# A change to a kernel

A Trainium2 kernel in Tile. Each change is traced through the code before it is run; then its result is given, and at the end why.

## The inputs

From the reference program:

~~~python
D_MODEL = 1024
BATCH = 1
SEQ = 1024
DEPTH = 1
N_META = 16
GLA_HEADS = 4
GLA_DK = D_MODEL // 2
GLA_DV = D_MODEL
GLA_DKH = GLA_DK // GLA_HEADS
GLA_DVH = GLA_DV // GLA_HEADS
GLA_RANK = 16
GATE_TAU = 16.0
CHUNK = 64
META_PAD = CHUNK - N_META
CONF_CH = D_MODEL
CONF_K = 31
D_FF = 2816
FFN_K = 3
IN_WIDTHS = (GLA_DK, GLA_DK, GLA_DV, GLA_DV, GLA_RANK, 2 * CONF_CH, D_MODEL, D_MODEL)
N_IN = sum(IN_WIDTHS)
RMS_EPS = 1e-6
LN_EPS = 1e-5
kernel_name = "gla_conformer_gated_hybrid_block"
_drawn_inputs = setup_inputs
def setup_inputs(seed: int = 0) -> dict:
    key = jax.random.key(seed)
    ks = jax.random.split(key, 24)
    nrm = lambda k, shape, s: jax.random.normal(k, shape, jnp.float32) * s
    return {
        "x": nrm(ks[0], (BATCH, SEQ, D_MODEL), 1.0),
        "meta_tokens": nrm(ks[1], (N_META, D_MODEL), 1.0),
        "norm_mix_g": 1.0 + nrm(ks[2], (DEPTH, D_MODEL), 0.02),
        "w_in": nrm(ks[3], (DEPTH, D_MODEL, N_IN), D_MODEL ** -0.5),
        "w_alpha_up": nrm(ks[4], (DEPTH, GLA_RANK, GLA_DK), GLA_RANK ** -0.5),
        "b_alpha": nrm(ks[5], (DEPTH, GLA_DK), 0.1),
        "gla_norm_g": 1.0 + nrm(ks[6], (DEPTH, GLA_DV), 0.02),
        "w_gla_o": nrm(ks[7], (DEPTH, GLA_DV, D_MODEL), GLA_DV ** -0.5),
        "conf_dw_w": nrm(ks[8], (DEPTH, CONF_K, CONF_CH), CONF_K ** -0.5),
        "conf_dw_b": nrm(ks[9], (DEPTH, CONF_CH), 0.02),
        "conf_ln_g": 1.0 + nrm(ks[10], (DEPTH, CONF_CH), 0.02),
        "conf_ln_b": nrm(ks[11], (DEPTH, CONF_CH), 0.02),
        "w_conf_o": nrm(ks[12], (DEPTH, CONF_CH, D_MODEL), CONF_CH ** -0.5),
        "w_out": nrm(ks[13], (DEPTH, D_MODEL, D_MODEL), D_MODEL ** -0.5),
        "norm_ffn_g": 1.0 + nrm(ks[14], (DEPTH, D_MODEL), 0.02),
        "w_up": nrm(ks[15], (DEPTH, D_MODEL, 2 * D_FF), D_MODEL ** -0.5),
        "ffn_dw_w": nrm(ks[16], (DEPTH, FFN_K, D_FF), FFN_K ** -0.5),
        "ffn_dw_b": nrm(ks[17], (DEPTH, D_FF), 0.02),
        "w_down": nrm(ks[18], (DEPTH, D_FF, D_MODEL), D_FF ** -0.5),
        "final_norm_g": 1.0 + nrm(ks[19], (D_MODEL,), 0.02),
    }
def setup_inputs(seed=0):
    import zlib
    import numpy as np
    out = dict(_drawn_inputs(seed))
    spreads = {}
    factors = {'norm_mix_g': 3.497,
     'b_alpha': 3.729,
     'gla_norm_g': 8.0,
     'conf_dw_b': 19.407,
     'conf_ln_g': 59.064,
     'conf_ln_b': 64.0,
     'norm_ffn_g': 12.124,
     'ffn_dw_b': 16.78,
     'final_norm_g': 8.046}
    for name, (base, spread) in spreads.items():
        noise = np.random.default_rng([zlib.crc32(name.encode()), seed]).standard_normal(out[name].shape)
        drawn = base * np.exp(spread * noise) if base else spread * noise
        out[name] = __import__('jax').numpy.asarray(drawn.astype(out[name].dtype))
    for name, factor in factors.items():
        out[name] = (out[name] * factor).astype(out[name].dtype)
    return out
~~~

## The kernel

This version passes the check below. Parts that the changes do not touch are left out, as marked.

~~~python
from collections import deque
from contextlib import ExitStack
import numpy as np
import concourse.bass as bass
import concourse.tile as tile
from concourse import mybir
from concourse.masks import make_identity
F32 = mybir.dt.float32
F32R = mybir.dt.float32r
U8 = mybir.dt.uint8
AF = mybir.ActivationFunctionType
ALU = mybir.AluOpType
P = 128
D = 1024
KT = D // P
SEQ = 1024
META = 16
L = SEQ + META
T0 = META - 2
LQ = L - T0
HEADS = 4
DVH = 256
CH = 128
NCH = SEQ // CH
TAU = 16.0
CONV_K = 31
DFF = 2816
FT = DFF // P
G = 2
RMS_EPS = 1e-6
LN_EPS = 1e-5
# ... lines 32 to 37 stand in the diff
PV = {}
_o = 0
for _n, _w in [("mix_g", KT), ("b_alpha", HEADS), ("gla_g", KT), ("dw_w", KT * CONV_K), ("dw_b", KT),
               ("ln_g", KT), ("ln_b", KT), ("ffn_g", KT), ("fdw_w", FT * 3), ("fdw_b", FT), ("fin_g", KT)]:
    PV[_n] = _o
    _o += _w
NPV = _o
def level_masks():
    m = np.zeros((P, len(FINE), CH), np.float32)
    j, i = np.arange(P)[:, None], np.arange(P)[None, :]
    for n, s in enumerate(FINE):
        m[:, n] = (j // (2 * s) == i // (2 * s)) & (j % (2 * s) < s) & (i % (2 * s) >= s)
    return m.reshape(P, -1)
def build(ctx, tc, xT, w_mix, w_o3, w_up, w_dn, w_au, pvec, masks, outT):
    nc = tc.nc
# ... lines 53 to 79 stand in the diff
    ident = cst.tile([P, P], F32, name="ident")
    make_identity(nc, ident)
    msk = cst.tile([P, len(FINE) * CH], U8, name="msk")
# ... lines 83 to 89 stand in the diff
        return pv[:, PV[name] + i : PV[name] + i + 1]
    epsr = cst.tile([P, 1], F32, name="epsr")
    V.memset(epsr, RMS_EPS)
    epsl = cst.tile([P, 1], F32, name="epsl")
    V.memset(epsl, LN_EPS)
    def exp_ln_tables():
        tc.keep_in_program_order(S.preload_act_table_set("natural_log_exp_and_others"))
    def load_alpha(src):
        with tc.high_priority(offset=4000):
            raw = wraw.tile([P, 1024], F32, tag="raw", name="wr_a")
            hl = wspl.tile([P, 1024], F32R, tag="hi", name="wh_a")
            nc.sync.dma_start(raw, src)
            S.activation(hl, raw, AF.Copy)
# ... lines 103 to 118 stand in the diff
        if wlo is None:
            for k, (wk, (hi, lo)) in enumerate(pairs):
                PE.matmul(out, whi[:, wk], hi[:, c0:c1], start=k == 0, stop=False)
                PE.matmul(out, whi[:, wk], lo[:, c0:c1], start=False, stop=k == n - 1)
            return
        for k, (wk, (hi, lo)) in enumerate(pairs):
# ... lines 125 to 130 stand in the diff
        for c0, n in chunks:
            pt = psum()
            mm3(pt[:, :n], whi, wlo, pairs, (off + c0, off + c0 + n))
            evac(pt[:, :n], c0, n)
            tick()
    def blocks_by_chunk(items, act):
        ws = [next_w() for _ in items]
        for c in range(len(items[0][0])):
            for (whi, wlo), (chunks, off, evac) in zip(ws, items):
                c0, n = chunks[c]
                pairs = [(slice(k * P, (k + 1) * P), act[k]) for k in range(KT)]
                pt = psum()
                mm3(pt[:, :n], whi, wlo, pairs, (off + c0, off + c0 + n))
                evac(pt[:, :n], c0, n)
    def split(src, hi, lo, eng=None):
        S.activation(hi, src, AF.Copy)
        (eng or V).tensor_tensor(lo, src, hi.bitcast(F32), op=ALU.subtract)
    def rsqrt_from(pt, out, n, eps, tmp):
        ms, a, _ = tmp
        V.tensor_scalar(ms, pt, eps, None, op0=ALU.add)
        S.activation(a, ms, AF.Ln)
        S.activation(a, a, AF.Exp, scale=-0.5)
        V.tensor_tensor(out, a, a, op=ALU.mult)
        V.scalar_tensor_tensor(out, out, -0.5, ms, op0=ALU.mult, op1=ALU.mult)
        V.scalar_tensor_tensor(out, out, 1.5, a, op0=ALU.add, op1=ALU.mult)
    def chunk_tmps(n):
        return [tmp512()[:, :n] for i in range(2)] + [None]
    conv_q, gla_q, ln_q = deque(), deque(), deque()
    rate = {"conv": 0.0, "gla": 0.0, "ln": 0.0, "conv_due": 0.0, "gla_due": 0.0, "ln_due": 0.0}
    def step(q):
        while q:
            if next(q[0], None) is not None:
# ... lines 163 to 173 left out
    exp_ln_tables()
    xs = [slot(nm="x") for _ in range(KT)]
    u = [(slot(F32R, "uh"), slot(F32R, "ul")) for _ in range(KT)]
    for ci, (c0, n) in enumerate(CHUNKS_S):
        with tc.high_priority(offset=0 if ci else 20000):
            for k in range(KT):
                nc.sync.dma_start(xs[k][:, c0 : c0 + n], xT[k, :, c0 : c0 + n])
        if ci == 0:
            nc.scalar.dma_start(pv, pvec)
    wraw_a = slot(nm="wau")
    nc.scalar.dma_start(wraw_a[:, :512], w_au)
    S.activation(wau, wraw_a[:, :512], AF.Copy)
    V.tensor_tensor(wau[64:80, :], wraw_a[64:80, :512], wau[64:80, :].bitcast(F32), op=ALU.subtract)
    mraw = slot(nm="mraw")
    nc.scalar.dma_start(mraw[:, : len(FINE) * CH], masks)
    V.tensor_copy(msk, mraw[:, : len(FINE) * CH])
    V.tensor_scalar(nba, pv[:, PV["b_alpha"] : PV["b_alpha"] + HEADS], -1.0, None, op0=ALU.mult)
    for c0, n in CHUNKS_S:
        pt = psumg()
        for k in range(0, KT, 2):
            xa, xb = (xs[k + e][:, c0 : c0 + n] for e in range(2))
            sa, sb = tmp512(), tmp512()
            S.activation(sa[:, :n], xa, AF.Square)
            V.tensor_tensor(sb[:, :n], xb, xb, op=ALU.mult)
            V.tensor_tensor(sa[:, :n], sa[:, :n], sb[:, :n], op=ALU.add)
            PE.matmul(pt[:, :n], ones, sa[:, :n], start=(k == 0), stop=(k == KT - 2))
        rs = tmp512()
        rsqrt_from(pt[:, :n], rs[:, :n], n, RMS_EPS, chunk_tmps(n))
        for k in range(KT):
            xc = xs[k][:, c0 : c0 + n]
            V.scalar_tensor_tensor(xc, xc, pcol("mix_g", k), rs[:, :n], op0=ALU.mult, op1=ALU.mult)
            split(xc, u[k][0][:, c0 : c0 + n], u[k][1][:, c0 : c0 + n], PO if k % 2 else V)
    NB_A, NB_Q, NB_K, NB_V, NB_R, NB_C1, NB_C2, NB_G, NB_H = 0, 1, 5, 9, 17, 25, 33, 41, 49
    order = [NB_A]
    for h in range(HEADS):
        order += [NB_Q + h, NB_K + h, NB_V + 2 * h, NB_V + 2 * h + 1]
        for i in (2 * h, 2 * h + 1):
            order += [NB_C2 + i, NB_C1 + i]
        if h:
# ... lines 213 to 232 stand in the diff
    og_d = [dr.tile([P, LQ], F32, name=f"og_d{i}") for i in range(KT)]
    gg_d = [dr.tile([P, LQ], F32, name=f"gg_d{i}") for i in range(KT)]
    gc_d = [dr.tile([P, LQ], F32, name=f"gc_d{i}") for i in range(KT)]
    a_sb = slot(F32R, "a")
    def ev_a(pt, c0, n):
        sl = slice(c0, c0 + n)
        S.activation(a_sb[:, sl], pt, AF.Copy)
        V.tensor_tensor(a_sb[32:48, sl], pt[32:48], a_sb[32:48, sl].bitcast(F32), op=ALU.subtract)
    def copy_ev(dst, scale=1.0):
        return lambda pt, c0, n: S.activation(dst[:, c0 : c0 + n], pt, AF.Copy, scale=scale)
    q, k = slot(nm="q"), slot(nm="k")
    blocks_by_chunk([(CHUNKS_S, 0, ev_a), ([(max(a - T0, 0), n - (0 if a else T0)) for a, n in CHUNKS_S], T0,
                                           copy_ev(q, float(P) ** -0.5)), (CHUNKS_S, 0, copy_ev(k))], u)
    def log_alpha(h):
        r = slot(nm="r")
        l = slot(nm="l")
        nb = slot(nm="nb")
        for c0, n in CHUNKS_L:
            pt = psumg()
            PE.matmul(pt[:, :n], wau[:, h * P : (h + 1) * P], a_sb[:, c0 : c0 + n], start=True, stop=True)
            S.activation(r[:, c0 : c0 + n], pt[:, :n], AF.Relu, bias=nba[:, h : h + 1], scale=-1.0)
            S.activation(l[:, c0 : c0 + n], pt[:, :n], AF.Abs, bias=pcol("b_alpha", h))
        S.activation(l[:, :L], l[:, :L], AF.Exp, scale=-1.0)
        S.activation(l[:, :L], l[:, :L], AF.Ln, bias=1.0)
        for c0, n in [(0, META)] + [(META + i * CH, CH) for i in range(NCH)]:
            V.tensor_tensor_scan(nb[:, c0 : c0 + n], r[:, c0 : c0 + n], l[:, c0 : c0 + n], initial=0.0,
                                 op0=ALU.add, op1=ALU.add)
        return nb
    ysum = slot(nm="ysum")
    def conv(i, c):
        y = slot(nm="y")
        V.tensor_scalar(y[:, :LQ], c[:, 0:LQ], pcol("dw_w", i * CONV_K), pcol("dw_b", i), op0=ALU.mult, op1=ALU.add)
        yield 1
        for j in range(1, CONV_K):
            V.scalar_tensor_tensor(y[:, :LQ], c[:, j : j + LQ], pcol("dw_w", i * CONV_K + j), y[:, :LQ],
                                   op0=ALU.mult, op1=ALU.add)
            yield 1
        nc.sync.dma_start(y_d[i], y[:, :LQ])
        if i == 0:
            PO.tensor_copy(ysum[:, :LQ], y[:, :LQ])
        else:
            PO.tensor_tensor(ysum[:, :LQ], ysum[:, :LQ], y[:, :LQ], op=ALU.add)
        yield 1
    def c_pair(i):
        sg = slot(nm="sg")
        c = slot(nm="c")
        PO.memset(c[:, 0:META], 0.0)
        block(next_w(), u, CHUNKS_L, 0,
              lambda pt, c0, n: S.activation(sg[:, c0 : c0 + n], pt, AF.Sigmoid))
        block(next_w(), u, CHUNKS_L, 0,
              lambda pt, c0, n: V.tensor_tensor(c[:, META + c0 : META + c0 + n], pt, sg[:, c0 : c0 + n], op=ALU.mult))
        conv_q.append(conv(i, c))
    def gla(h, q, k, vt):
        nb = log_alpha(h)
        yield 1
        kx = k[:, META : META + SEQ]
        qx = q[:, 1 : 1 + SEQ]
        nx = nb[:, META : META + SEQ]
        np_ = nb[:, META - 1 : META - 1 + SEQ]
        vtok = [slot(nm="vt"), slot(nm="vt")]
        vmeta = small([16, DVH], "vmeta", bufs=1)
        pt = psumg()
# ... lines 295 to 352 left out
        def level(s):
# ... lines 354 to 357 left out
            E = slot(nm="E")
            Ev = E[:, :SEQ].rearrange("p (b t) -> p b t", t=2 * s)
            ref = nv[:, :, s - 1 : s].broadcast_to([P, SEQ // (2 * s), s])
            V.tensor_tensor(Ev[:, :, 0:s], ref, nv[:, :, 0:s], op=ALU.subtract)
            PO.tensor_tensor(Ev[:, :, s : 2 * s], pv_[:, :, s : 2 * s], ref, op=ALU.subtract)
            S.activation(E[:, :SEQ], E[:, :SEQ], AF.Exp, scale=-1.0 / TAU)
            V.tensor_tensor(Ev[:, :, 0:s], Ev[:, :, 0:s], kv[:, :, 0:s], op=ALU.mult)
            PO.tensor_tensor(Ev[:, :, s : 2 * s], Ev[:, :, s : 2 * s], qv[:, :, s : 2 * s], op=ALU.mult)
            return E
        Pc = Pt.rearrange("p (c t) -> p c t", t=CH)
        for s in BANDS:
            X = level(s)
            yield 1
            pt = psumg()
            w = NCH * s
            for c in range(NCH):
                for b in range(64 // s):
                    t0 = c * CH + 2 * s * b
                    PE.matmul(pt[2 * s * b : 2 * s * b + s, c * s : (c + 1) * s], X[:, t0 : t0 + s],
                              X[:, t0 + s : t0 + 2 * s], start=True, stop=True)
            for b in range(64 // s):
                p0 = 2 * s * b
                src = pt[p0 : p0 + s, :w].rearrange("p (c t) -> p c t", t=s)
                dst = Pc[p0 : p0 + s, :, p0 + s : p0 + 2 * s]
                if b % 2:
                    S.activation(dst, src, AF.Copy)
                else:
                    V.tensor_copy(dst, src)
            yield 1
        for n, s in enumerate(FINE):
            if s > 1:
                X = level(s)
                yield 1
# ... lines 391 to 393 left out
            for c4 in range(2):
                pt = psumg()
                for e in range(4):
                    sl = slice((c4 * 4 + e) * CH, (c4 * 4 + e + 1) * CH)
                    PE.matmul(pt[:, e * CH : (e + 1) * CH], lt[:, sl], rt[:, sl], start=True, stop=True)
                mk = msk[:, n * CH : (n + 1) * CH].rearrange("p (b t) -> p b t", t=2 * s)[:, :, s : 2 * s]
                for e in range(4):
                    sl = slice((c4 * 4 + e) * CH, (c4 * 4 + e + 1) * CH)
                    V.copy_predicated(
                        Pt[:, sl].rearrange("p (b t) -> p b t", t=2 * s)[:, :, s : 2 * s], mk,
                        pt[:, e * CH : (e + 1) * CH].rearrange("p (b t) -> p b t", t=2 * s)[:, :, s : 2 * s])
                yield 1
        o = [slot(nm="o"), slot(nm="o")]
        for c in range(NCH):
            op = psumg()
            PE.matmul(op[:, :DVH], qd[:, c * CH : (c + 1) * CH], st, start=True, stop=False)
            PE.matmul(op[:, :DVH], Pt[:, c * CH : (c + 1) * CH], vc(c), start=False, stop=True)
            kv_ps = psumg()
            PE.matmul(kv_ps[:, :DVH], kdT[:, c * CH : (c + 1) * CH], vc(c), start=True, stop=True)
            st2 = small([P, DVH], "st", bufs=3)
            V.scalar_tensor_tensor(st2, st, dec[:, c : c + 1], kv_ps[:, :DVH], op0=ALU.mult, op1=ALU.add)
# ... lines 415 to 428 stand in the diff
        V.tensor_scalar(rst, ss, 1.0 / DVH, RMS_EPS, op0=ALU.mult, op1=ALU.add)
        PO.tensor_tensor(rst, rst, nhalf[:, : NCH + 1], op=ALU.pow)
        for c in range(NCH):
            oc = o[c // 4][:, (c % 4) * DVH : (c % 4 + 1) * DVH]
            V.tensor_scalar(oc, oc, rst[:, c : c + 1], None, op0=ALU.mult)
        V.tensor_scalar(om, om, rst[:2, NCH : NCH + 1], None, op0=ALU.mult)
        yield 1
        for d in range(2):
            og = slot(nm="og")
            gcol = pcol("gla_g", 2 * h + d)
            pt = psumg()
            PE.transpose(pt[:, 0:2], om[:, d * P : (d + 1) * P], ident[:2, :2])
            S.activation(og[:, 0 : LQ : LQ - 1], pt[:, 0:2], AF.Copy, scale=gcol)
            for c4 in range(2):
                pt = psumg()
                for e in range(4):
                    PE.transpose(pt[:, e * P : (e + 1) * P], o[c4][:, e * DVH + d * P : e * DVH + (d + 1) * P], ident)
                S.activation(og[:, 1 + c4 * 512 : 1 + c4 * 512 + 512], pt, AF.Copy, scale=gcol)
            ogs[2 * h + d] = og
            yield 1
    ogs = {}
    def r_block(i):
        og = ogs.pop(i)
        sr = slot(nm="sr")
        def ev(pt, c0, n):
            sl = slice(c0, c0 + n)
            S.activation(sr[:, sl], pt, AF.Silu)
            PO.tensor_tensor(og[:, sl], og[:, sl], sr[:, sl], op=ALU.mult)
        block(next_w(), u, CHUNKS_Q, T0, ev)
        nc.sync.dma_start(og_d[i], og[:, :LQ])
    rate["conv"], rate["gla"] = 2.2, 1.4
    for h in range(HEADS):
        vt = [slot(nm="vT"), slot(nm="vT")]
        if h:
            q, k = slot(nm="q"), slot(nm="k")
            block(next_w(), u, CHUNKS_Q, T0, copy_ev(q, float(P) ** -0.5))
            block(next_w(), u, CHUNKS_L, 0, copy_ev(k))
        for d in range(2):
            block(next_w(), u, CHUNKS_L, 0, copy_ev(vt[d]))
# ... lines 468 to 473 left out
        gla_q.append(gla(h, q, k, vt))
    ys = [None] * KT
    def layer_norm():
        for i in range(KT):
            ys[i] = slot(nm="yr")
            nc.sync.dma_start(ys[i][:, :LQ], y_d[i])
        m = slot(nm="mean")
        for c0, n in CHUNKS_Q:
            pt = psumg()
            PE.matmul(pt[:, :n], ones, ysum[:, c0 : c0 + n], start=True, stop=True)
            S.activation(m[:, c0 : c0 + n], pt[:, :n], AF.Copy)
        yield 1
        sums = [slot(nm="s2a"), slot(nm="s2b")]
        for i in range(KT):
            V.tensor_tensor(ys[i][:, :LQ], ys[i][:, :LQ], m[:, :LQ], op=ALU.subtract)
            acc = sums[i % 2]
            if i < 2:
                S.activation(acc[:, :LQ], ys[i][:, :LQ], AF.Square)
            else:
                q2 = slot(nm="q2")
                S.activation(q2[:, :LQ], ys[i][:, :LQ], AF.Square)
                (V if i % 2 else PO).tensor_tensor(acc[:, :LQ], acc[:, :LQ], q2[:, :LQ], op=ALU.add)
            yield 1
        exp_ln_tables()
        for c0, n in CHUNKS_Q:
            pt = psumg()
            PE.matmul(pt[:, :n], ones, sums[0][:, c0 : c0 + n], start=True, stop=False)
            PE.matmul(pt[:, :n], ones, sums[1][:, c0 : c0 + n], start=False, stop=True)
            rsqrt_from(pt[:, :n], m[:, c0 : c0 + n], n, LN_EPS, chunk_tmps(n))
            yield 1
        for i in range(KT):
            V.tensor_tensor(ys[i][:, :LQ], ys[i][:, :LQ], m[:, :LQ], op=ALU.mult)
            S.activation(ys[i][:, :LQ], ys[i][:, :LQ], AF.Silu, bias=pcol("ln_b", i), scale=pcol("ln_g", i))
            yield 1
    def gate_block(dst):
        t = slot(nm="gate")
        block(next_w(), u, CHUNKS_Q, T0,
              lambda pt, c0, n: S.activation(t[:, c0 : c0 + n], pt, AF.Sigmoid))
        nc.sync.dma_start(dst, t[:, :LQ])
    def reload(src, nm):
        t = slot(nm=nm)
        nc.sync.dma_start(t[:, :LQ], src)
        return t
    def split_all(raws):
        out = [(slot(F32R, "sh"), slot(F32R, "sl")) for _ in raws]
        for c0, n in CHUNKS_Q:
            for raw, (hi, lo) in zip(raws, out):
                split(raw[:, c0 : c0 + n], hi[:, c0 : c0 + n], lo[:, c0 : c0 + n])
        return out
    for i in range(KT):
        gate_block(gg_d[i])
    drain(gla_q)
    for i in (6, 7):
        r_block(i)
    drain(conv_q)
    ln_q.append(layer_norm())
    rate["ln"] = 1.1
    for i in range(KT):
        if i == KT - 1:
            drain(ln_q)
            ogr = [reload(og_d[j], "ogr") for j in range(KT)]
        gate_block(gc_d[i])
    ogp = split_all(ogr)
    br = []
    for i in range(KT):
        gg = reload(gg_d[i], "gg")
        block(next_w(), ogp, CHUNKS_Q, 0,
# ... lines 541 to 667 stand in the diff
def kernel(**inputs):
    import concourse.bacc as bacc
    from concourse.bass_utils import run_bass_kernel_spmd
    a = {k: np.asarray(v) for k, v in inputs.items()}
    f = lambda n: a[n][0]
    xT = np.concatenate([a["meta_tokens"], a["x"][0]], axis=0).T.reshape(KT, P, L)
    w_in = f("w_in")
    wa = np.zeros((D, P), w_in.dtype)
    w_au = np.zeros((P, 512), w_in.dtype)
    for p in range(0, P, 32):
        wa[:, p : p + 16] = w_in[:, 3072:3088]
        w_au[p : p + 16] = f("w_alpha_up")
# ... lines 680 to 686 stand in the diff
        cols(f("norm_mix_g")), cols(f("b_alpha")), cols(f("gla_norm_g")), taps(f("conf_dw_w")), cols(f("conf_dw_b")),
        cols(f("conf_ln_g")), cols(f("conf_ln_b")), cols(f("norm_ffn_g")), taps(f("ffn_dw_w")), cols(f("ffn_dw_b")),
        cols(a["final_norm_g"])], axis=1)
    arrays = {"xT": xT, "w_mix": w_mix, "w_o3": w_o3, "w_up": w_up, "w_dn": w_dn, "w_au": w_au,
              "pvec": pvec, "masks": level_masks()}
    arrays = {k: np.ascontiguousarray(v) for k, v in arrays.items()}
    nc = bacc.Bacc("TRN2", target_bir_lowering=False, num_devices=1)
    args = [nc.dram_tensor(f"in_{k}", v.shape, mybir.dt.from_np(v.dtype), kind="ExternalInput").ap()
            for k, v in arrays.items()]
    outT = nc.dram_tensor("outT", (KT, P, SEQ), F32, kind="ExternalOutput").ap()
    with tile.TileContext(nc) as tc, ExitStack() as ctx:
        build(ctx, tc, *args, outT)
    r = run_bass_kernel_spmd(nc, [{f"in_{k}": v for k, v in arrays.items()}], core_ids=[0])
    got = np.asarray(r.results[0]["outT"])
    return np.ascontiguousarray(got.reshape(D, SEQ).T).reshape(1, SEQ, D)
~~~

## The check

Each version is built for the chip and then run in the instruction-level simulator with its race detector on. The run must end, and the outputs must be finite and agree with the reference within bounds. A version can fail by a data race, a semaphore race, a deadlock, NaN or inf, wrong values, a read of memory that it has not written, or a refusal by the build. The simulator fills memory that was never written with NaN and refuses most reads of bytes that still belong to an earlier tile. Tile gives a tile its slot at its first write; tiles of one tag take their slots in the order in which the code first writes them, while other ready work may be reordered; a deadlock over slots is found when the kernel is built.

## Change 1, to the kernel above

~~~diff
--- before.py
+++ after.py
@@ -32,6 +32,10 @@
 SLOT = 1056
 CHUNKS_S = [(0, 256), (256, 392), (648, 392)]
 CHUNKS_L = [(0, 348), (348, 346), (694, 346)]
+HT = 516
+QT = HT // 2
+HEADS_UP = 3
+CHUNKS_H = [(0, QT), (QT, QT), (HT, QT), (HT + QT, LQ - HT - QT)]
 CHUNKS_Q = [(0, 342), (342, 342), (684, 342)]
 BANDS = [64, 32, 16]
 FINE = [8, 4, 2, 1]
@@ -53,27 +57,37 @@
     V, S, PO, PE = nc.vector, nc.scalar, nc.gpsimd, nc.tensor
     cst = ctx.enter_context(tc.tile_pool(name="cst", bufs=1))
     slots = ctx.enter_context(tc.tile_pool(name="slots", bufs=35))
-    wraw = ctx.enter_context(tc.tile_pool(name="wraw", bufs=2))
+    wraw = ctx.enter_context(tc.tile_pool(name="wraw", bufs=3))
     wspl = ctx.enter_context(tc.tile_pool(name="wspl", bufs=3))
     sm = ctx.enter_context(tc.tile_pool(name="sm", bufs=2))
-    ps = ctx.enter_context(tc.tile_pool(name="ps", bufs=4, space=bass.MemoryType.PSUM))
-    psg = ctx.enter_context(tc.tile_pool(name="psg", bufs=4, space=bass.MemoryType.PSUM))
+    uid = [0]
+    banks = {}
+    def open_banks(**pools):
+        if "stack" in banks:
+            banks["stack"].close()
+        banks["stack"] = ExitStack()
+        for name, (bufs, width) in pools.items():
+            uid[0] += 1
+            pool = tc.tile_pool(name=f"{name}_{uid[0]}", bufs=bufs, space=bass.MemoryType.PSUM)
+            banks[name] = (banks["stack"].enter_context(pool), width)
     dr = ctx.enter_context(tc.tile_pool(name="dr", bufs=1, space=bass.MemoryType.DRAM))
-    uid = [0]
     def slot(dt=F32, nm="s"):
         uid[0] += 1
         return slots.tile([P, SLOT], dt, tag="slot", name=f"{nm}_{uid[0]}")
-    def psum(nm="mm"):
+    def bank(name):
         uid[0] += 1
-        return ps.tile([P, 512], F32, tag="mm", name=f"p{nm}_{uid[0]}")
-    def psumg(nm="g"):
-        uid[0] += 1
-        return psg.tile([P, 512], F32, tag="g", name=f"pg{nm}_{uid[0]}")
+        pool, width = banks[name]
+        return pool.tile([P, width], F32, tag=name, name=f"{name}_{uid[0]}")
+    def psum():
+        return bank("mm")
+    def psumg():
+        return bank("g")
+    open_banks(mm=(4, 512), g=(4, 512))
     def small(shape, tag, dt=F32, bufs=None):
         uid[0] += 1
         return sm.tile(shape, dt, tag=tag, name=f"{tag}_{uid[0]}", bufs=bufs)
     def tmp512():
-        return small([P, 512], "t512", bufs=6)
+        return small([P, 520], "t512", bufs=6)
     pv = cst.tile([P, NPV], F32, name="pv")
     ones = cst.tile([P, P], F32, name="ones")
     V.memset(ones, 1.0 / D)
@@ -83,7 +97,7 @@
     Pt = cst.tile([P, SEQ], F32, name="Pt")
     PO.memset(Pt, 0.0)
     wau = cst.tile([P, 512], F32R, name="wau")
-    nhalf = cst.tile([P, 16], F32, name="nhalf")
+    nhalf = cst.tile([P, NCH + 1], F32, name="nhalf")
     V.memset(nhalf, -0.5)
     nba = cst.tile([P, HEADS], F32, name="nba")
     def pcol(name, i):
@@ -103,16 +117,22 @@
             lo, full = (t.rearrange("p (k n) -> p k n", n=P)[:, :, 96:112] for t in (hl, raw))
             V.tensor_tensor(lo, full, lo.bitcast(F32), op=ALU.subtract)
         return hl, None
+    def load_raw(src):
+        uid[0] += 1
+        raw = wraw.tile([P, 1024], F32, tag="raw", name=f"wr_{uid[0]}")[:, : src.shape[-1]]
+        nc.sync.dma_start(raw, src)
+        return raw
+    def split_w(raw, eng=None):
+        uid[0] += 1
+        n = raw.shape[-1]
+        hi = wspl.tile([P, 1024], F32R, tag="hi", name=f"wh_{uid[0]}")[:, :n]
+        lo = wspl.tile([P, 1024], F32R, tag="lo", name=f"wl_{uid[0]}")[:, :n]
+        S.activation(hi, raw, AF.Copy)
+        (eng or V).tensor_tensor(lo, raw, hi.bitcast(F32), op=ALU.subtract)
+        return hi, lo
     def load_w(src, eng=None):
         with tc.high_priority(offset=4000):
-            uid[0] += 1
-            raw = wraw.tile([P, 1024], F32, tag="raw", name=f"wr_{uid[0]}")
-            hi = wspl.tile([P, 1024], F32R, tag="hi", name=f"wh_{uid[0]}")
-            lo = wspl.tile([P, 1024], F32R, tag="lo", name=f"wl_{uid[0]}")
-            nc.sync.dma_start(raw, src)
-            S.activation(hi, raw, AF.Copy)
-            (eng or V).tensor_tensor(lo, raw, hi.bitcast(F32), op=ALU.subtract)
-        return hi, lo
+            return split_w(load_raw(src), eng)
     def mm3(out, whi, wlo, pairs, cols, first=True, last=True):
         n = len(pairs)
         c0, c1 = cols
@@ -125,6 +145,10 @@
             PE.matmul(out, whi[:, wk], hi[:, c0:c1], start=first and k == 0, stop=False)
             PE.matmul(out, whi[:, wk], lo[:, c0:c1], start=False, stop=False)
             PE.matmul(out, wlo[:, wk], hi[:, c0:c1], start=False, stop=last and k == n - 1)
+    def operand(t, n=2 * HT, eng=None):
+        hi, lo = slot(F32R, "oph"), slot(F32R, "opl")
+        split(t[:, :n], hi[:, :n], lo[:, :n], eng)
+        return hi, lo
     def block(w, act, chunks, off, evac):
         whi, wlo = w
         pairs = [(slice(k * P, (k + 1) * P), act[k]) for k in range(KT)]
@@ -213,20 +237,15 @@
             order += [NB_R + 2 * h - 2, NB_R + 2 * h - 1]
     order += [NB_G + i for i in range(8)] + [NB_R + 6, NB_R + 7] + [NB_H + i for i in range(8)]
     seq = [w_mix[i] for i in order]
+    w_alpha = seq[0]
     seq += [w_o3[i] for i in range(16)]
-    seq += [w_o3[16 + i] for _ in range(3) for i in range(8)]
-    NG = FT // G
-    for g in range(NG):
-        for f in range(g * G, (g + 1) * G):
-            seq += [w_up[f], w_up[FT + f]]
-        if g:
-            seq += [w_dn[2 * (g - 1)], w_dn[2 * (g - 1) + 1]]
-    seq += [w_dn[2 * (NG - 1)], w_dn[2 * (NG - 1) + 1]]
+    seq += [w_o3[16 + i] for _ in range(2) for i in range(8)]
     wq = deque()
     wpos = [0]
     def next_w(ahead=1):
         while wpos[0] < len(seq) and len(wq) < ahead + 1:
-            wq.append(load_w(seq[wpos[0]], PO if wpos[0] < 51 else V) if wpos[0] else load_alpha(seq[0]))
+            src = seq[wpos[0]]
+            wq.append(load_alpha(src) if src is w_alpha else load_w(src, PO if wpos[0] < 51 else V))
             wpos[0] += 1
         return wq.popleft()
     y_d = [dr.tile([P, LQ], F32, name=f"y_d{i}") for i in range(KT)]
@@ -415,14 +434,14 @@
             st = st2
             oc = o[c // 4][:, (c % 4) * DVH : (c % 4 + 1) * DVH]
             S.activation(oc, op[:, :DVH], AF.Copy)
-            junk = small([P, DVH], "junk", bufs=1)
+            junk = tmp512()[:, :DVH]
             S.activation(junk, op[:, :DVH], AF.Square, accum_out=ss[:, c : c + 1])
             yield 1
         om_ps = psumg()
         PE.matmul(om_ps[:2, :DVH], pms, vmeta, start=True, stop=False)
         PE.matmul(om_ps[:2, :DVH], qe, st, start=False, stop=True)
-        om = small([2, DVH], "om", bufs=1)
-        junk = small([P, DVH], "junk", bufs=1)
+        om = tmp512()[:2, :DVH]
+        junk = tmp512()[:, :DVH]
         S.activation(om, om_ps[:2, :DVH], AF.Copy)
         S.activation(junk[:2, :], om, AF.Square, accum_out=ss[:2, NCH : NCH + 1])
         rst = small([P, NCH + 1], "rst")
@@ -541,127 +560,239 @@
               lambda pt, c0, n: V.tensor_tensor(gg[:, c0 : c0 + n], pt, gg[:, c0 : c0 + n], op=ALU.mult))
         br.append(gg)
     cfp = split_all(ys)
-    mg = []
+    mg = [[], []]
     for i in range(KT):
         gc = reload(gc_d[i], "gc")
-        hi, lo = slot(F32R, "mh"), slot(F32R, "ml")
+        if i % 2 == 0:
+            for half in mg:
+                half.append((slot(F32R, "mh"), slot(F32R, "ml")))
         def ev(pt, c0, n):
             sl = slice(c0, c0 + n)
+            d0 = (i % 2) * HT + c0 % HT
+            hi, lo = mg[c0 // HT][i // 2]
             V.tensor_tensor(gc[:, sl], pt, gc[:, sl], op=ALU.mult)
             V.tensor_tensor(gc[:, sl], gc[:, sl], br[i][:, sl], op=ALU.add)
-            split(gc[:, sl], hi[:, sl], lo[:, sl])
-        block(next_w(), cfp, CHUNKS_Q, 0, ev)
-        mg.append((hi, lo))
-    h1 = [slot(nm="h1") for _ in range(KT)]
-    for i in range(KT):
-        nc.sync.dma_start(h1[i][:, :LQ], xT[i, :, T0:L])
-    u2 = mg
+            split(gc[:, sl], hi[:, d0 : d0 + n], lo[:, d0 : d0 + n])
+        block(next_w(), cfp, CHUNKS_H, 0, ev)
+    def pair_cols(t, c0, n):
+        return t[:, : 2 * HT].rearrange("p (k t) -> p k t", t=HT)[:, :, c0 : c0 + n]
+    h1_d = [dr.tile([P, LQ], F32, name=f"h1_d{i}") for i in range(KT)]
+    un = [[], []]
     exp_ln_tables()
-    for c0, n in CHUNKS_Q:
-        sl = slice(c0, c0 + n)
-        sacc = tmp512()
+    def normalise(hf, hh, chunks, sums):
+        width = chunks[-1][0] + chunks[-1][1]
+        un[hf] = [slot(nm="un") for _ in range(KT // 2)]
+        rs = tmp512()
+        for (c0, n), sq in zip(chunks, sums):
+            pt = psumg()[:, :n]
+            PE.matmul(pt, ones, sq[:, :n], start=True, stop=True)
+            rsqrt_from(pt, rs[:, c0 : c0 + n], n, RMS_EPS, chunk_tmps(n))
+        for j in (2, 3, 0, 1):
+            if width < HT:
+                V.memset(pair_cols(un[hf][j], width, HT - width), 0.0)
+            for e in range(2):
+                V.scalar_tensor_tensor(pair_cols(un[hf][j], 0, width)[:, e], pair_cols(hh[j], 0, width)[:, e],
+                                       pcol("ffn_g", 2 * j + e), rs[:, :width], op0=ALU.mult, op1=ALU.mult)
+    due = None
+    for hf in range(2):
+        hh = [slot(nm="hh") for _ in range(KT // 2)]
+        width = min(HT, LQ - hf * HT)
         for i in range(KT):
-            def ev(pt, c0, n):
-                V.tensor_tensor(h1[i][:, sl], pt, h1[i][:, sl], op=ALU.add)
+            nc.sync.dma_start(pair_cols(hh[i // 2], 0, width)[:, i % 2], xT[i, :, T0 + hf * HT : T0 + hf * HT + width])
+        chunks = [(c0 - hf * HT, n) for c0, n in CHUNKS_H[2 * hf : 2 * hf + 2]]
+        sums = [tmp512() for _ in chunks]
+        for i in range(KT):
+            whi, wlo = next_w()
+            for c, (c0, n) in enumerate(chunks):
+                pt = psum()[:, :n]
+                for k in range(KT):
+                    a0 = (k % 2) * HT + c0
+                    mm3(pt, whi, wlo, [(slice(k * P, (k + 1) * P), mg[hf][k // 2])], (a0, a0 + n), k == 0, k == KT - 1)
+                h = pair_cols(hh[i // 2], c0, n)[:, i % 2]
+                V.tensor_tensor(h, pt, h, op=ALU.add)
                 if i == 0:
-                    S.activation(sacc[:, :n], h1[i][:, sl], AF.Square)
+                    S.activation(sums[c][:, :n], h, AF.Square)
                 else:
                     sq = tmp512()
-                    S.activation(sq[:, :n], h1[i][:, sl], AF.Square)
-                    PO.tensor_tensor(sacc[:, :n], sacc[:, :n], sq[:, :n], op=ALU.add)
-            block(next_w(), mg, [(c0, n)], 0, ev)
-        pt = psumg()
-        PE.matmul(pt[:, :n], ones, sacc[:, :n], start=True, stop=True)
-        rs = tmp512()
-        rsqrt_from(pt[:, :n], rs[:, :n], n, RMS_EPS, chunk_tmps(n))
-        for i in range(KT):
-            t = tmp512()
-            V.scalar_tensor_tensor(t[:, :n], h1[i][:, sl], pcol("ffn_g", i), rs[:, :n], op0=ALU.mult, op1=ALU.mult)
-            split(t[:, :n], u2[i][0][:, sl], u2[i][1][:, sl], PO if i % 2 else V)
-    acts = {}
-    def up(f):
+                    S.activation(sq[:, :n], h, AF.Square)
+                    (V if i == KT - 1 else PO).tensor_tensor(sums[c][:, :n], sums[c][:, :n], sq[:, :n], op=ALU.add)
+            nc.sync.dma_start(h1_d[i][:, hf * HT : hf * HT + width], pair_cols(hh[i // 2], 0, width)[:, i % 2])
+            if hf and i == 1:
+                normalise(*due)
+                B11, B21 = ([operand(t) for t in un[0][a : a + 2]] for a in (0, 2))
+        due = (hf, hh, chunks, sums)
+    normalise(*due)
+    open_banks(prod=(4, 1024))
+    act_d = [dr.tile([P, SEQ], F32, name=f"act_d{f}") for f in range(FT)]
+    def unit_weights(f):
+        with tc.high_priority(offset=4000):
+            r1, r2 = load_raw(w_up[f]), load_raw(w_up[FT + f])
+            w1 = None if f < HEADS_UP else split_w(r1)
+            a11, a12, a21, a22 = r1[:, :512], r1[:, 512:], r2[:, :512], r2[:, 512:]
+            s1, s2 = Pt[:, 512:], Pt[:, :512]
+            PO.tensor_tensor(s1, a21, a22, op=ALU.add)
+            PO.tensor_tensor(s2, s1, a11, op=ALU.subtract)
+            V.tensor_tensor(a11, a11, a21, op=ALU.subtract)
+            V.tensor_tensor(a12, a12, s2, op=ALU.subtract)
+            if f < HEADS_UP:
+                w34, w21 = split_w(r1, PO), split_w(Pt)
+            else:
+                w21, w34 = split_w(Pt), split_w(r1, PO)
+            return w1, w21, w34, split_w(a22)
+    def product(w, c0, op):
+        pt = bank("prod")
+        whi, wlo = w
+        for q in range(2):
+            for k in range(4):
+                hi, lo = op[k // 2]
+                a0 = (k % 2) * HT + q * QT
+                mm3(pt[:, q * 512 : q * 512 + QT], whi, wlo, [(slice(c0 + k * P, c0 + (k + 1) * P), (hi, lo))],
+                    (a0, a0 + QT), k == 0, k == 3)
+        return pt.rearrange("p (q t) -> p q t", t=512)[:, :, :QT]
+    def halves(t):
+        return t.rearrange("p (q t) -> p q t", t=QT)
+    def unit_head(w1):
+        p1 = halves(tmp512()[:, :HT])
         a = slot(nm="fa")
-        bt = slot(nm="fb") if f == 0 else None
-        if f == 0:
-            blocks_by_chunk([(CHUNKS_Q, 0, copy_ev(a)),
-                             ([(0, 340), (340, 342), (682, 342)], 2, copy_ev(bt))], u2)
+        S.activation(p1, product(w1, 0, B11), AF.Copy)
+        V.tensor_tensor(halves(a[:, :HT]), product(w1, 512, B21), p1, op=ALU.add)
+        return p1, a
+    def unit(f, ws, head):
+        w1, w21, w34, w2 = ws
+        t2, t3, t4 = (halves(tmp512()[:, :HT]) for _ in range(3))
+        b = slot(nm="fb")
+        if head:
+            p1, a = head
+            p3 = product(w34, 512, B22)
+            p5 = product(w21, 512, T[1])
+            p7 = product(w34, 0, T[3])
+            V.tensor_tensor(t2, product(w21, 0, T[2]), p1, op=ALU.add)
         else:
-            block(next_w(), u2, CHUNKS_Q, 0, copy_ev(a))
+            p1 = halves(tmp512()[:, :HT])
+            a = slot(nm="fa")
+            S.activation(p1, product(w1, 0, B11), AF.Copy)
+            V.tensor_tensor(t2, product(w21, 0, T[2]), p1, op=ALU.add)
+            V.tensor_tensor(halves(a[:, :HT]), product(w1, 512, B21), p1, op=ALU.add)
+            p5 = product(w21, 512, T[1])
+            p3 = p7 = None
+        a1, b0, b1 = (halves(t[:, c : c + HT]) for t, c in ((a, HT), (b, 0), (b, HT)))
+        V.tensor_tensor(t4, p5, t2, op=ALU.add)
+        V.tensor_tensor(t3, p7 if head else product(w34, 0, T[3]), t2, op=ALU.add)
+        V.tensor_tensor(b1, p5, t3, op=ALU.add)
+        V.tensor_tensor(a1, p3 if head else product(w34, 512, B22), t4, op=ALU.add)
+        V.tensor_tensor(b0, product(w2, 0, T[4]), t3, op=ALU.add)
         y = slot(nm="fy")
         V.tensor_scalar(y[:, :SEQ], a[:, 0:SEQ], pcol("fdw_w", 3 * f), pcol("fdw_b", f), op0=ALU.mult, op1=ALU.add)
         for j in (1, 2):
             V.scalar_tensor_tensor(y[:, :SEQ], a[:, j : j + SEQ], pcol("fdw_w", 3 * f + j), y[:, :SEQ],
                                    op0=ALU.mult, op1=ALU.add)
         S.activation(y[:, :SEQ], y[:, :SEQ], AF.Silu)
-        hi, lo = slot(F32R, "fh"), slot(F32R, "fl")
-        def ev(pt, c0, n):
-            sl = slice(c0, c0 + n)
-            V.tensor_tensor(y[:, sl], pt, y[:, sl], op=ALU.mult)
-            split(y[:, sl], hi[:, sl], lo[:, sl], PO)
-        if f == 0:
-            ev(bt[:, :SEQ], 0, SEQ)
-        else:
-            block(next_w(), u2, [(0, 512), (512, 512)], 2, ev)
-        acts[f] = (hi, lo)
-    def down_tile(g, w, n, c0, cn):
-        whi, wlo = w
-        pt = psum()
-        pairs = [(slice(e * 512 + n * P, e * 512 + (n + 1) * P), acts[g * G + e]) for e in range(G)]
-        mm3(pt[:, :cn], whi, wlo, pairs, (c0, c0 + cn))
-        return pt[:, :cn]
-    def down(g):
-        for hf in range(2):
-            w = next_w()
-            for n in range(4):
-                i = hf * 4 + n
-                for c0 in (0, 512):
-                    pt = down_tile(g, w, n, c0, 512)
-                    sl = slice(2 + c0, 2 + c0 + 512)
-                    V.tensor_tensor(h1[i][:, sl], pt, h1[i][:, sl], op=ALU.add)
-    def down_last(g):
-        ws = [next_w(1), next_w(0)]
-        exp_ln_tables()
-        on_pool = (2, 5)
-        def finish(c0, cn, sl, pt):
-            rs = tmp512()[:, :cn]
-            rsqrt_from(pt, rs, cn, RMS_EPS, chunk_tmps(cn))
-            yield 1
-            for m in range(KT):
-                if m in on_pool:
-                    PO.tensor_tensor(h1[m][:, sl], h1[m][:, sl], rs, op=ALU.mult)
-                else:
-                    V.scalar_tensor_tensor(h1[m][:, sl], h1[m][:, sl], pcol("fin_g", m), rs,
-                                           op0=ALU.mult, op1=ALU.mult)
-                (nc.sync if m % 2 else nc.scalar).dma_start(outT[m, :, c0 : c0 + cn], h1[m][:, sl])
-                yield 1
-        due = iter(())
-        for c0, cn in [(0, 512), (512, 256), (768, 256)]:
-            sl = slice(2 + c0, 2 + c0 + cn)
-            stat = psumg()[:, :cn]
-            for i in range(KT):
-                pt = down_tile(g, ws[i // 4], i % 4, c0, cn)
-                V.tensor_tensor(h1[i][:, sl], pt, h1[i][:, sl], op=ALU.add)
-                sq = tmp512()[:, :cn]
-                S.activation(sq, h1[i][:, sl], AF.Square)
-                if i in on_pool:
-                    S.activation(h1[i][:, sl], h1[i][:, sl], AF.Copy, scale=pcol("fin_g", i))
-                if i in (0, 2, 4):
-                    sq0 = sq
-                else:
-                    if i in (1, 3, 5):
-                        V.tensor_tensor(sq, sq, sq0, op=ALU.add)
-                    PE.matmul(stat, ones, sq, start=(i == 1), stop=(i == KT - 1))
-            for _ in due:
-                pass
-            due = finish(c0, cn, sl, stat)
+        V.tensor_tensor(y[:, :SEQ], y[:, :SEQ], b[:, 2 : 2 + SEQ], op=ALU.mult)
+        nc.sync.dma_start(act_d[f], y[:, :SEQ])
+    heads = [unit_head(load_w(w_up[f])) for f in range(HEADS_UP)]
+    w = slice(0, 2 * HT)
+    B22 = [operand(t) for t in un[1][2:]]
+    T = {1: [], 2: [], 3: [], 4: []}
+    for j in range(2):
+        V.tensor_tensor(un[0][j][:, w], un[1][j][:, w], un[0][j][:, w], op=ALU.subtract)
+        T[1].append(operand(un[0][j]))
+    for j in range(2):
+        V.tensor_tensor(un[0][j][:, w], un[1][2 + j][:, w], un[0][j][:, w], op=ALU.subtract)
+        (PO if j else V).tensor_tensor(un[1][j][:, w], un[1][2 + j][:, w], un[1][j][:, w], op=ALU.subtract)
+        T[3].append(operand(un[1][j], eng=PO))
+    for j in range(2):
+        T[2].append(operand(un[0][j]))
+        V.tensor_tensor(un[0][2 + j][:, w], un[0][2 + j][:, w], un[0][j][:, w], op=ALU.subtract)
+        T[4].append(operand(un[0][2 + j], eng=PO))
+    ws = [unit_weights(0), unit_weights(1)]
+    for f in range(FT):
+        if 0 < f < FT - 1:
+            ws.append(unit_weights(f + 1))
+        unit(f, ws.pop(0), heads.pop(0) if heads else None)
+    open_banks(mm=(4, 512), g=(4, 512))
+    on_pool = (2, 5)
+    pieces = [(0, 8), (8, 16), (16, FT)]
+    groups = [(0, 1), (2, 3), (4, 5), (6,), (7,)]
+    seq[:] = [w_dn[n][:, a * P : b * P] for _ in range(2) for ns in groups for a, b in pieces for n in ns]
+    wpos[0] = len(order)
+    seq[:0] = [None] * len(order)
+    def load_acts(hf):
+        out = []
+        for j in range(FT // 2):
+            raw = slot(nm="ar")
+            for e in range(2):
+                nc.sync.dma_start(raw[:, e * 512 : (e + 1) * 512], act_d[2 * j + e][:, hf * 512 : (hf + 1) * 512])
+            out.append(operand(raw, 1024))
+        return out
+    def finish(hf, c0, cn, h2, pt):
+        rs = tmp512()[:, :cn]
+        rsqrt_from(pt, rs, cn, RMS_EPS, chunk_tmps(cn))
+        yield 1
+        for m in range(KT):
+            h = h2[m // 2][:, (m % 2) * 512 + c0 : (m % 2) * 512 + c0 + cn]
+            if m in on_pool:
+                PO.tensor_tensor(h, h, rs, op=ALU.mult)
+            else:
+                V.scalar_tensor_tensor(h, h, pcol("fin_g", m), rs, op0=ALU.mult, op1=ALU.mult)
+            (nc.sync if m % 2 else nc.scalar).dma_start(outT[m, :, hf * 512 + c0 : hf * 512 + c0 + cn], h)
+            yield 1
+    due = iter(())
+    for hf in range(2):
+        acts = load_acts(hf)
+        h2 = [slot(nm="h2") for _ in range(KT // 2)]
+        chunks = [(0, 256), (256, 256)] if hf else [(0, 512)]
+        stats = [psumg()[:, :cn] for _, cn in chunks]
+        odd = [None] * len(chunks)
+        def column(n):
+            return h2[n // 2][:, (n % 2) * 512 : (n % 2) * 512 + 512]
+        def rows(pt, n, piece, w, c0, cn):
+            for f in range(*pieces[piece]):
+                a0 = (f % 2) * 512 + c0
+                mm3(pt, w[0], w[1], [(slice(f % 8 * P, (f % 8 + 1) * P), acts[f // 2])], (a0, a0 + cn),
+                    f == 0, f == FT - 1)
+        def collect(pt, n, c0, cn):
+            h = column(n)
+            V.tensor_tensor(h[:, c0 : c0 + cn], pt, h[:, c0 : c0 + cn], op=ALU.add)
+            for c, (s0, sn) in enumerate(chunks):
+                if c0 <= s0 and s0 + sn <= c0 + cn:
+                    sq = tmp512()[:, :sn]
+                    S.activation(sq, h[:, s0 : s0 + sn], AF.Square)
+                    if n in (0, 2, 4):
+                        odd[c] = sq
+                    else:
+                        if n < 6:
+                            V.tensor_tensor(sq, sq, odd[c], op=ALU.add)
+                        PE.matmul(stats[c], ones, sq, start=n == 1, stop=n == KT - 1)
+            if n in on_pool:
+                S.activation(h, h, AF.Copy, scale=pcol("fin_g", n))
+        for ns in groups:
+            for n in ns:
+                nc.sync.dma_start(column(n), h1_d[n][:, 2 + hf * 512 : 2 + (hf + 1) * 512])
+            if ns == (KT - 1,):
+                ws = [next_w(2) for _ in pieces]
+                for ci, (c0, cn) in enumerate(chunks):
+                    pt = psum()[:, :cn]
+                    for piece in range(len(pieces)):
+                        rows(pt, KT - 1, piece, ws[piece], c0, cn)
+                    collect(pt, KT - 1, c0, cn)
+                    if ci + 1 < len(chunks):
+                        for _ in finish(hf, c0, cn, h2, stats[ci]):
+                            pass
+            else:
+                pts = [psum() for _ in ns]
+                for piece in range(len(pieces)):
+                    for pt, n in zip(pts, ns):
+                        rows(pt, n, piece, next_w(2), 0, 512)
+                for pt, n in zip(pts, ns):
+                    collect(pt, n, 0, 512)
+            for _ in range(3 * len(ns)):
+                next(due, None)
         for _ in due:
             pass
-    for g in range(NG):
-        for f in range(g * G, (g + 1) * G):
-            up(f)
-        if g:
-            down(g - 1)
-    down_last(NG - 1)
+        due = finish(hf, *chunks[-1], h2, stats[-1])
+    for _ in due:
+        pass
+    banks["stack"].close()
 def blocks(w):
     k, n = w.shape
     return w.reshape(k // P, P, n // P, P).transpose(2, 1, 0, 3).reshape(n // P, P, k)
@@ -680,7 +811,7 @@
     w_mix = blocks(np.concatenate([wa, w_in[:, :3072], w_in[:, 3088:]], axis=1))
     w_o3 = np.concatenate([blocks(f("w_gla_o")), blocks(f("w_conf_o")), blocks(f("w_out"))], axis=0)
     w_up = blocks(f("w_up"))
-    w_dn = f("w_down").reshape(FT // G, G, P, 2, 512).transpose(0, 3, 2, 1, 4).reshape(2 * FT // G, P, G * 512)
+    w_dn = blocks(f("w_down"))
     cols = lambda v: v.reshape(-1, P).T
     taps = lambda w: w.T.reshape(-1, P, w.shape[0]).transpose(1, 0, 2).reshape(P, -1)
     pvec = np.concatenate([
~~~

### Trace

1. Hunks in order.
 - Constants: `HT = 516`, `QT = 258`, `CHUNKS_H` = (0,258), (258,258), (516,258), (774,252).
 - Pools: `wraw` 2→3 buffers; PSUM pools opened through `open_banks`; `t512` widened to 520 columns; `nhalf` 16→9.
 - Weights: `load_raw`/`split_w` factored out of `load_w`; `operand` added (tag `slot`).
 - `seq` shortened, later refilled in place; `w_alpha` marks the first weight.
 - GLA: `junk` and `om` move to `t512`.
 - Merge, `w_out`, normalise, up and down rewritten; new DRAM `h1_d`, `act_d`; PSUM tag `prod`, 4 × 1024; `w_dn` in another layout.

2. SBUF space, in bytes per partition.
 - `slots` 35·4224 = 147840; `wraw` 12288; `wspl` 24576; `t512` 6·2080 = 12480.
 - `cst`: pv 1584, ones, ident and msk 512 each, Pt 4096, wau 2048, nhalf at most 64, three small columns of 32: 9424.
 - Visible `sm`: vmeta 1024, st 3072, rst 128.
 - Sum 210832 against about 208 KiB, so about 2,000 remain for the small tiles in lines left out (`ss`, `dec`, `qe`, `pms` among them).
 - Growth is 4096 + 192 less the 2048 of `junk` and `om`. The visible lines fit; the unseen remainder stays open.

3. PSUM. `mm` and `g` take 4 + 4 banks of 2 KiB; `prod` takes 4 tiles of two banks. `banks["stack"].close()` precedes each reopening. Does code between the openings still ask for `mm` or `g`? `unit_head`, `unit` and `operand` call only `bank("prod")`. The final stack is closed before `ctx`. Closed.

4. Accumulation flags. `product` calls `mm3` with one pair and `k == 0, k == 3`, so start comes once per q. q=0 writes columns 0:258 and q=1 512:770, separate banks. By the Trainium skill's PSUM page a starting matmul clears only its own bank's bits, so the second start leaves the first sum alone. In `rows`, interleaved n use separate `psum()` tiles, with start at f=0 and stop at f=21. Closed.

5. `om` in `t512`. It lives from its Copy to the second transpose. No six later `t512` writes are required before that last read, since layer norm starts after `drain(gla_q)`. Only `om[:2, :256]` is written and read. Closed.

6. Merge slots. At i=6: cfp 16, `br` 2, old `mg` 12, `gc` 1, new `mg` 4: 35 of 35. Is anything else live? `ys` ended in `split_all`, ogp in the `br` loop, u in the gate blocks, the mean in layer norm. It fits exactly; at i=7 one `br` is gone. Columns: c0=774 gives d0 = (i%2)·516 + 258, n=252, so half 1 writes 0:510 and 516:1026. The `w_out` reads, `a0 = (k % 2) * HT + c0` with chunks (0,258), (258,252), stay inside those.

7. `t512` at `hf and i == 1`. Live: `sums` of half 0 (2) and of half 1 (2). In `normalise` the first matmul finishes with `sums0[0]`; then `ms`, `a` and `rs` are written, live with `sums0[1]` and two `sums1`: six of six. The second chunk first retires `sums0[1]`. Fits.
 - Slots there: mg[1] 8, hh 4+4, un 4, operands 8: 28.

8. Padding. Half 1 has width 510; `V.memset(pair_cols(un[hf][j], width, HT - width), 0.0)` fills columns 510:516 of both e. `operand` reads 0:1032, all written. xT is read to 14+516+510 = 1040 = L. `h1_d` receives 516 + 510 = 1026 columns.

9. The algebra, with A rows (up, gate) and B columns (token halves).
 - Weights: Pt = [A21+A22−A11 | A21+A22]; r1 becomes [A11−A21 | A12−S2], after the `w1` split for f≥3, while f<3 loaded its own copy for the heads.
 - T1 = B12−B11, T2 = B22−T1, T3 = B22−B12; `un[0][2 + j] - un[0][j]` is B21−T2, the negative of Winograd's T4.
 - `unit`: t2 = P1+P6, t4 = t2+P5, t3 = t2+P7; a = [P1+P2 | t4+P3]; b = [t3+A22(B21−T2) | t3+P5]. These are C11, C12, C21, C22.
 - In-place order: B11 and B21 are split before T1; B22 is split before its raw tiles retire; T1 is split before T2 overwrites it; T2 is split before T4. Closed.

10. Slots in the up phase. Start: un 8, B11/B21 8, three head `a`: 19. B22 makes 23, T1 27. T3 ends at 27 as un[1] retires. T2/T4 peak at 32 and end at 31. Unit 0 adds `b` and `y`: 33. Later units hold 28 + 3. Fits in 35. `t512` in unit 0: three p1, t2, t4, t3: six.

11. Weight buffers. Question: four splits per unit with three `hi`, plus the next unit's weights issued ahead: a cycle?
 - f<3: order w34, w21, w2 fills three; unit f needs only these. Weights of f+1 wait for releases by unit f, which needs none of them.
 - f≥3: w2 waits for `w1`, whose readers P1 and P2 need neither w34 nor w2. Then w2 takes that slot.
 - `raw` is written r1(f), r2(f), r1(f+1), r2(f+1): the fourth waits for r1(f), freed by splits in the order above. Pt is reused only after the split of w21(f), which is ahead in the same chain. Other ready work may pass a blocked split. No cycle.
 - Old Pt content was last read in GLA, before these writes; the write-after-read is tracked.

12. `prod` slots. Head unit: p3, p5, p7, P6 fill four; P6, p7 and p3 retire before P4 is needed. Other units: P1, P6, P2, p5, then p7 takes P1's place; p5 lasts to `b1`, which needs only p7. Each Vector add has one PSUM input, as the PSUM page demands. Pool touches SBUF only.

13. Down. `seq` gives 24 pieces per half, outer pieces and inner n, matching the loops; the last group takes three for n=7. Widths 1024, 1024, 768 match `f % 8`. `wq` was empty: 57+16+16 weights consumed. `next_w(2)` holds three; in the last group the loads beyond them wait for pieces whose matmuls need nothing later. `blocks(w_down)` gives [8, 128, 2816], the lhsT layout.
 - Slots: acts 22, h2 4+4, raw: about 31. `t512`: a lingering `rs` plus four squares: five.
 - Statistics: n=0,2,4 are kept and added at 1,3,5; 6 and 7 go alone; start n=1, stop n=7. For n=2,5 the gain is applied after the square, and `finish` multiplies by `rs` only. Correct.

14. `exp_ln_tables()` before the final `finish` is gone. Would Ln read a wrong table? The Trainium skill's ScalarE page says a compiler pass places a load before each activation needing one; Sigmoid and Silu rely on no printed preload. This costs time, not values.

15. Weighing. No fault is established. The tightest places are the 35 slots at i=6, closed by the `br` releases, and the six `t512` at the early `normalise`, closed by `PE.matmul(pt, ones, sq[:, :n]...)` retiring one sum before `ms`. The riskiest new access is the in-place T chain, closed by each `operand` call preceding its overwrite. The residual risk is SBUF space in unseen small tiles, then a build refusal. Forecast: the version passes.

Verdict before the run: it passes the check (chance of passing: 83 in 100).

### Result

The version passed the check.

## Why change 1 passed

A near version deadlocked:

~~~text
DeadlockException: Deadlock detected!
Tile wh_1132_10363 (needed by I-10365, InstActivation from kernel.py::129) is waiting for a slot of tag 'hi' of pool 'wspl' (bufs=3); all of that tag's slots are held by wh_1126_10342, wh_1127_10346, wh_1128_10350.
Tile wr_1154_10629 (needed by I-10630, InstDMACopy from kernel.py::122) is waiting for a slot of tag 'raw' of pool 'wraw' (bufs=2); all of that tag's slots are held by wr_1129_10354, wr_1130_10356.
If the tiles on a line above must be live at the same time, raise bufs= for their tag or give some of them another tag.
  line 827, in kernel: with tile.TileContext(nc) as tc, ExitStack() as ctx:
~~~

From that version to this one (the hunks that bear on the fault; 5 others are left out):

~~~diff
--- before.py
+++ after.py
@@ -35,4 +35,5 @@
 HT = 516
 QT = HT // 2
+HEADS_UP = 3
 CHUNKS_H = [(0, QT), (QT, QT), (HT, QT), (HT + QT, LQ - HT - QT)]
 CHUNKS_Q = [(0, 342), (342, 342), (684, 342)]
@@ -641,16 +628,16 @@
         with tc.high_priority(offset=4000):
             r1, r2 = load_raw(w_up[f]), load_raw(w_up[FT + f])
+            w1 = None if f < HEADS_UP else split_w(r1)
             a11, a12, a21, a22 = r1[:, :512], r1[:, 512:], r2[:, :512], r2[:, 512:]
-            sb = slot(nm="sw")
-            s1, s2, s3, s4 = Pt[:, 512:], Pt[:, :512], sb[:, :512], sb[:, 512:1024]
+            s1, s2 = Pt[:, 512:], Pt[:, :512]
             PO.tensor_tensor(s1, a21, a22, op=ALU.add)
             PO.tensor_tensor(s2, s1, a11, op=ALU.subtract)
-            V.tensor_tensor(s3, a11, a21, op=ALU.subtract)
-            V.tensor_tensor(s4, a12, s2, op=ALU.subtract)
-            w1 = split_w(r1)
-            w21 = split_w(Pt)
-            w34 = split_w(sb[:, :1024], PO)
-            w2 = split_w(a22)
-        return w1, w21, w34, w2
+            V.tensor_tensor(a11, a11, a21, op=ALU.subtract)
+            V.tensor_tensor(a12, a12, s2, op=ALU.subtract)
+            if f < HEADS_UP:
+                w34, w21 = split_w(r1, PO), split_w(Pt)
+            else:
+                w21, w34 = split_w(Pt), split_w(r1, PO)
+            return w1, w21, w34, split_w(a22)
     def product(w, c0, op):
         pt = bank("prod")
@@ -665,9 +652,9 @@
     def halves(t):
         return t.rearrange("p (q t) -> p q t", t=QT)
-    def unit_head(ws):
+    def unit_head(w1):
         p1 = halves(tmp512()[:, :HT])
         a = slot(nm="fa")
-        S.activation(p1, product(ws[0], 0, B11), AF.Copy)
-        V.tensor_tensor(halves(a[:, :HT]), product(ws[0], 512, B21), p1, op=ALU.add)
+        S.activation(p1, product(w1, 0, B11), AF.Copy)
+        V.tensor_tensor(halves(a[:, :HT]), product(w1, 512, B21), p1, op=ALU.add)
         return p1, a
     def unit(f, ws, head):
@@ -703,8 +690,22 @@
         V.tensor_tensor(y[:, :SEQ], y[:, :SEQ], b[:, 2 : 2 + SEQ], op=ALU.mult)
         nc.sync.dma_start(act_d[f], y[:, :SEQ])
+    heads = [unit_head(load_w(w_up[f])) for f in range(HEADS_UP)]
+    w = slice(0, 2 * HT)
+    B22 = [operand(t) for t in un[1][2:]]
+    T = {1: [], 2: [], 3: [], 4: []}
+    for j in range(2):
+        V.tensor_tensor(un[0][j][:, w], un[1][j][:, w], un[0][j][:, w], op=ALU.subtract)
+        T[1].append(operand(un[0][j]))
+    for j in range(2):
+        V.tensor_tensor(un[0][j][:, w], un[1][2 + j][:, w], un[0][j][:, w], op=ALU.subtract)
+        (PO if j else V).tensor_tensor(un[1][j][:, w], un[1][2 + j][:, w], un[1][j][:, w], op=ALU.subtract)
+        T[3].append(operand(un[1][j], eng=PO))
+    for j in range(2):
+        T[2].append(operand(un[0][j]))
+        V.tensor_tensor(un[0][2 + j][:, w], un[0][2 + j][:, w], un[0][j][:, w], op=ALU.subtract)
+        T[4].append(operand(un[0][2 + j], eng=PO))
     ws = [unit_weights(0), unit_weights(1)]
-    heads = [unit_head(w) for w in ws]
     for f in range(FT):
-        if 1 <= f < FT - 1:
+        if 0 < f < FT - 1:
             ws.append(unit_weights(f + 1))
         unit(f, ws.pop(0), heads.pop(0) if heads else None)
~~~

The place that could most easily break is the three `hi` slots of `wspl`. The near version split four weights per unit and issued `ws = [unit_weights(0), unit_weights(1)]` before both heads.

Counting `uid` from `wr_1129` and `wr_1130` (unit 1's raws) makes `wh_1126`, `wh_1127`, `wh_1128` unit 0's `w21`, `w34`, `w2`, and `wh_1132` unit 1's `w1`. The message says that `wh_1132` waits for a slot held by those three. Only `unit(0)` reads them, and it stands after `unit_head` of unit 1, which needs `wh_1132`. The `prod` tiles are first written in code order, so unit 0's products could not pass the blocked head. `wr_1154`, unit 2's first raw, waits as a consequence.

The rule is Tile's: slots are given at first write, in code order per tag. The message confirms the full tag.

Here `heads = [unit_head(load_w(w_up[f])) for f in range(HEADS_UP)]` uses up each head's split before any unit weights. Then `w1 = None if f < HEADS_UP else split_w(r1)` leaves three splits, exactly `bufs=3`, all read by that unit. From unit 3 on, the fourth split takes `w1`'s slot, whose readers need neither `w34` nor `w2`.

On a chip. No chip run of this version is shown, and a pass in the simulator leaves that open.

The trace in hindsight. The forecast was right. Step 11 decided it: for the first three units the three `hi` tiles fill the tag and unit f needs nothing from unit f+1; later, `w2` waits only for `w1`. It left unsaid that the heads' own splits are consumed before `unit_weights(0)`, though step 9 noted the separate copy. Step 15 ranked the T chain as riskiest, while the near run broke in the weight slots.

No step's conclusion is false, but two counts are slightly low. Step 2 rounds the small columns up to 32 bytes but not `pv`, which takes 1600, so its sum is 210848 bytes and about 1,980 remain. Step 10 gives later units 28 + 3 slots, while unit 1 still holds the third head's `a`, so it holds 28 + 4, within 35. The 35 slots at i=6 and the 89 weights taken before the up phase agree.

Step 2 left the small tiles in omitted lines open; the pass settles that they fit. It also settles that the `t512`, `prod` and `slot` tags have enough buffers, for the build and the simulator.

To carry over. When work of several units is hoisted ahead of the first unit, count the slots of each weight tag at the last hoisted use: if the later consumer cannot pass the hoisted work, the tiles held for it must leave a slot for the tile that the hoisted work still needs.
